# A change to a kernel

A Trainium2 kernel in raw Bass. Each change is traced through the code before it is run; then its result is given, and at the end why.

## The inputs

From the reference program:

~~~python
D_MODEL = 1024
BATCH = 1
SEQ = 256
DEPTH = 2
N_EVEN = (DEPTH + 1) // 2
N_ODD = DEPTH // 2
A_WIDTH = D_MODEL // 2
A_HEADS = 4
A_HEAD_DIM = A_WIDTH // A_HEADS
MLSTM_CHUNK = 128
CONV_WIDTH = 5
B_WIDTH = D_MODEL - A_WIDTH
B_GROUPS = 4
B_GROUP_DIM = B_WIDTH // B_GROUPS
SGU_CHUNK = 128
AB_IN = 4 * A_WIDTH + 4 * A_HEADS + 2 * B_WIDTH
C_HEADS = 16
C_NOPE = 64
C_ROPE = 32
C_V = 64
Q_LORA = 384
KV_LORA = 256
C_IN = Q_LORA + KV_LORA + C_ROPE
ROPE_BASE = 10000.0
Q_BLOCK = 128
D_FF = 4 * D_MODEL
EPS = 1e-6
DEPTH_2 = 1
N_HEADS = 16
HEAD_DIM = D_MODEL // N_HEADS
N_MIXERS = 2
CHUNK = 64
LEFT_CHUNKS = 8
BAND = (LEFT_CHUNKS + 1) * CHUNK
REL_CLIP = 128
N_REL = (CHUNK - 1) + REL_CLIP + 1
D_FF_2 = int(math.ceil(D_MODEL * 8 / 3 / 256) * 256)
N_A_LAYERS = (DEPTH_2 + N_MIXERS - 1) // N_MIXERS
RMS_EPS = 1e-6
_drawn_inputs = setup_inputs
def setup_inputs(seed=0):
    out = dict(first_inputs(seed))
    for name, value in second_inputs(seed + 1).items():
        if name != "x":
            out[name + "_2"] = value
    return out
def setup_inputs(seed=0):
    import zlib
    import numpy as np
    out = dict(_drawn_inputs(seed))
    spreads = {}
    factors = {'ab_norm': 2.903,
     'ab_head_g': 7.141,
     'ab_v_g': 7.022,
     'ab_bs': 7.614,
     'c_norm': 8.0,
     'c_q_g': 8.0,
     'c_kv_g': 8.0,
     'g_pre_mix_2': 3.263,
     'g_post_mix_2': 3.514,
     'g_pre_ffn_2': 3.67,
     'g_post_ffn_2': 4.847}
    for name, (base, spread) in spreads.items():
        noise = np.random.default_rng([zlib.crc32(name.encode()), seed]).standard_normal(out[name].shape)
        drawn = base * np.exp(spread * noise) if base else spread * noise
        out[name] = __import__('jax').numpy.asarray(drawn.astype(out[name].dtype))
    for name, factor in factors.items():
        out[name] = (out[name] * factor).astype(out[name].dtype)
    return out
~~~

## The kernel

This version passes the check below. Parts that the changes do not touch are left out, as marked.

~~~python
import math
from contextlib import ExitStack
import concourse.bass as bass
import numpy as np
from concourse import mybir
F32 = mybir.dt.float32
F32R = mybir.dt.float32r
I32 = mybir.dt.int32
ALU = mybir.AluOpType
ACT = mybir.ActivationFunctionType
AX = mybir.AxisListType
P = 128
D = 1024
KB = D // P
S = 256
TB = S // P
PIECE = 2048
RING = 3
EPS = 1e-6
NEG = -1.0e30
A_W, A_H, A_D, TAPS = 512, 4, 128, 5
PAD = (TAPS - 1) // 2
B_W, B_G = 512, 4
C_H, C_NOPE, C_ROPE, C_V = 16, 64, 32, 64
C_QK = C_NOPE + C_ROPE
# ... lines 26 to 28 left out
CH = 256
D_FF = 4096
FC = D_FF // CH
H2, HD2, CHUNK = 16, 64, 64
# ... lines 33 to 37 left out
P_QK, P_VA, P_VB, P_U, P_OA, P_AOUT = 0, 4, 6, 8, 10, 12
# ... lines 39 to 41 left out
P_UKV = P_UQ + 3
P_COUT = P_UKV + 2
P_FFN1 = P_COUT + 4
P_V2 = P_FFN1 + 2 * FC
P_QK2 = P_V2 + 4
P_O2 = P_QK2 + 8
P_GLU = P_O2 + 4
PIECES = P_GLU + 3 * GC
# ... lines 50 to 55 stand in the diff
VECS = 69 + TAPS * KB
JOBS = {}
for _name, _n, _w in [("ab0", 1, D), ("ab1", 1, D), ("vb", 8, 128), ("ha", 8, 128), ("ffn00", 1, D), ("ffn01", 1, D),
                      ("c0", 1, D), ("c1", 1, D), ("cq0", 1, Q_LORA), ("ckv0", 1, KV_LORA),
# ... lines 60 to 62 left out
    JOBS[_name] = (sum(v[1] for v in JOBS.values()), _n, _w)
JOB_AT = {name: i for i, name in enumerate(JOBS)}
SS_ACT = ["ab0", "ab1", "ffn00", "ffn01", "c0", "c1", "cq0", "ckv0", "cq1", "ckv1", "ffn10", "ffn11", "fin0", "fin1",
          "pre0", "pre1", "pm0", "pm1", "glu0", "glu1", "pf0", "pf1"]
# ... lines 67 to 73 stand in the diff
PI_2 = float(np.float32(round((TWO_PI - PI_1) * 2 ** 20) / 2 ** 20))
PI_3 = TWO_PI - PI_1 - PI_2
ROUND = 1.5 * 2.0 ** 23
PI_IN = 3.1415925
def build(nc, d, out):
    ctx = ExitStack()
    with ctx:
        def sb(name, shape, dt=F32):
            return ctx.enter_context(nc.sbuf_tensor(name, shape, dt))
        def sem(name):
            return ctx.enter_context(nc.semaphore(name))
        psum = ctx.enter_context(nc.psum_tensor("psum", [P, 8, 512], F32))
# ... lines 86 to 89 left out
        xn = sb("xn", [P, TB, D])
        h_hi = sb("h_hi", [P, KB, S], F32R)
        h_lo = sb("h_lo", [P, KB, S], F32R)
# ... lines 93 to 95 left out
        g_hi = sb("g_hi", [P, 3, 2 * S], F32R)
        g_lo = sb("g_lo", [P, 3, 2 * S], F32R)
# ... lines 98 to 109 left out
        n_stat = sum(v[1] for v in JOBS.values())
# ... lines 111 to 120 left out
        rel_t = sb("rel_t", [H2, N_REL])
# ... lines 122 to 174 left out
        qfT = cc(C_H, S)
        v_tok = cc(TB, D)
        prob = cc(2, 2 * S)
        probT = cc(2, 2 * S)
# ... lines 179 to 181 left out
        nmax = cc(2, C_H)
        psm = cc(2, C_H)
        pinv = cc(2, C_H)
# ... lines 185 to 189 left out
        v2 = c2(TB, D)
        s2 = c2(2, 3 * P)
        prob2 = c2(2, 3 * P)
        probT2 = c2(2, 3 * P)
        nmax2 = c2(2, H2)
        psm2 = c2(2, H2)
        pinv2 = c2(2, H2)
# ... lines 197 to 232 left out
        xn_ready = sem("xn_ready")
        turned = sem("turned")
        h_hi_ready = sem("h_hi_ready")
        h_lo_ready = sem("h_lo_ready")
# ... lines 237 to 283 left out
        evac_vc1 = sem("evac_vc1")
        evac_q = sem("evac_q")
# ... lines 286 to 293 stand in the diff
        w_in = d["ab_w_in"][0].rearrange("(k p) n -> p k n", p=P)
        w_uv0 = 4 * A_W + 4 * A_H
        def rows_of(w, k0, k1):
            return w.rearrange("(k p) n -> p k n", p=P)[:, k0:k1, :]
        def cols_of(w, k0, k1, c0, c1):
            return w.rearrange("(k p) n -> p k n", p=P)[:, k0:k1, c0:c1]
# ... lines 300 to 303 left out
        for first, c0 in ((P_VA, 1024), (P_OA, 1536), (P_U, w_uv0), (P_VB, w_uv0 + B_W)):
            for j in range(2):
                SRC[first + j] = cols_of(ab_w, 4 * j, 4 * j + 4, c0, c0 + 512)
        for first, w in ((P_AOUT, d["ab_w_out"][0]), (P_COUT, d["c_w_out"][0]), (P_O2, d["w_o_2"][0])):
            for j in range(4):
                rows = PAIRS[T_AMIX][j] if first == P_AOUT else j
                SRC[first + j] = rows_of(w, 2 * rows, 2 * rows + 2)
        for j, (k0, k1) in enumerate(((0, 3), (3, 6), (6, 8))):
            SRC[P_CIN + j] = rows_of(c_w, k0, k1)
# ... lines 313 to 316 left out
        for j in range(8):
            c0 = (j % 2) * D + (j // 2) * CH
            SRC[P_QK2 + j] = cols_of(qkv, 0, KB, c0, c0 + CH)
# ... lines 320 to 326 left out
        def part(t, n, a):
            w = width(n)
            return t[:, n % RING, 0:w].rearrange("p (a b) -> p a b", a=a)
        def views(n, t, is_raw):
# ... lines 331 to 335 left out
            else:
                w = w.rearrange("p (k v h e) -> p v k h e", k=2, h=8, v=2)
# ... lines 338 to 343 stand in the diff
            c = VEC[name] + i
            return cols[:, c:c + 1]
        def gain(t, k):
            if t == T_AB:
                return col("ab_norm", k)
            if t == T_AMIX:
# ... lines 350 to 354 left out
            if t == T_LAT:
# ... lines 356 to 376 left out
        def _(sp):
# ... lines 378 to 434 left out
            for tb in range(TB):
                for half in range(2):
                    cs = slice(half * 512, (half + 1) * 512)
# ... lines 438 to 441 left out
        def _(pool):
            steps = [0]
            def step(ins):
                steps[0] += 1
                ins.then_inc(pool_step, 1)
                pool.wait_ge(pool_step, steps[0])
# ... lines 448 to 453 left out
            def rms(name):
                c0, n, w = JOBS[name]
# ... lines 456 to 459 left out
                step(pool.tensor_scalar(msq[:, c0:c0 + n], ssq[:, c0:c0 + n], 1.0 / w, EPS, ALU.mult, ALU.add))
                power = mone[:, :] if name in SQUARED else mhalf[:, 0:n]
                pool.tensor_tensor(rstd[:, c0:c0 + n], msq[:, c0:c0 + n], power, ALU.pow)\
# ... lines 463 to 476 left out
            pool.dma_start(rel_dram.ap(), rel_ext[:, :].unsqueeze(1).to_broadcast([H2, P, EXT])).then_inc(rel_stored, 16)
            for name in ("ffn00", "ffn01", "c0", "c1", "cq0", "ckv0", "cq1", "ckv1"):
                rms(name)
            pool.wait_ge(krT_ready, 1)
            pool.tensor_copy(kfT[C_NOPE:C_QK, 0:C_H, :],
# ... lines 482 to 488 stand in the diff
                    pool.dma_start(fin_row, d["final_norm"].partition_broadcast(P)).then_inc(rows2_loaded, 16)
                    pool.dma_start(pm_row, d["g_post_mix_2"][0].partition_broadcast(P)).then_inc(rows2_loaded, 16)
# ... lines 491 to 497 left out
        def _(act):
            steps = [0]
            def step(ins):
                steps[0] += 1
                ins.then_inc(act_step, 1)
                act.wait_ge(act_step, steps[0])
            def hi(n):
                if n >= PIECES:
                    return
                act.wait_ge(arrived[n % RING], 16 * (n // RING + 1))
                if n >= RING:
                    act.wait_ge(piece_used, n - RING + 1)
                for dst, src in zip(views(n, w_hi, False), views(n, raw, True)):
                    ins = act.activation(dst, src, ACT.Copy)
                ins.then_inc(hi_ready, 1)
            def hi_loop(n0, i):
                slot = n0 % RING
                act.wait_ge(arrived[slot], 16 * (n0 // RING + 1) + 32 * i)
                act.wait_ge(piece_used, n0 - RING + 1 + 6 * i)
                act.activation(w_hi[:, slot, :], raw[:, slot, :], ACT.Copy).then_inc(hi_ready, 1)
# ... lines 518 to 529 stand in the diff
                    act.wait_ge(ss_act, sums[0])
                sums[0] += 1
                act.activation(junk[:, 0:src.shape[-1]], src, ACT.Square, scale=scale,
# ... lines 533 to 537 left out
            def row_out(n, b):
                act.wait_ge(row_spread, n + 1)
                act.activation(r_row[:, :], bank(b)[:, 0:S], ACT.Copy).then_inc(row_ready, 1)
# ... lines 541 to 546 left out
            act.activation(cols[:, 0:KB], bank(0)[:, 0:KB], ACT.Copy).then_inc(cols_ready, 1)
            act.wait_ge(cols_ready, 1)
            turn(T_AB)
            act.wait_ge(arrived[0], 16)
            for c in range(2):
                cs = slice(c * PIECE // 2, (c + 1) * PIECE // 2)
                act.activation(w_hi[:, 0, cs], raw[:, 0, cs], ACT.Copy).then_inc((hi_half, hi_ready)[c], 1)
            act.wait_ge(gw_loaded, 16)
            act.activation(gw_hi[:, :, :], gw_raw[:, :, :], ACT.Copy).then_inc(gw_hi_ready, 1)
# ... lines 556 to 558 left out
            hi(1)
            hi(2)
            act.wait_ge(vecs_turned, 2)
            act.activation(wsT[:, :, :], bank(1).rearrange("p (g t) -> p g t", g=B_G), ACT.Copy)
            act.activation(cols[:, KB:], bank(3)[:, KB:VECS], ACT.Copy).then_inc(cols_ready, 1)
# ... lines 564 to 572 left out
            for j in range(4):
                hi(P_QK + j + RING)
            act.wait_ge(rstd_ready, JOB_AT["ab1"] + 1)
            hi(P_VA + RING)
# ... lines 577 to 585 left out
            act.activation(a_col[:, :, :], tc[:, 0], ACT.Copy).then_inc(gcols_ready, 1)
# ... lines 587 to 597 left out
            def decay_of(u):
# ... lines 599 to 604 left out
                at = back * A_H + h
# ... lines 606 to 633 left out
            def ffn(first, hb, t, jobs, x_at):
# ... lines 635 to 637 left out
                def hidden(c, r, n_w1):
# ... lines 639 to 643 left out
                    act.activation(g_hi[:, r, :], g_act[:, r, :], ACT.Square).then_inc(g_hi_ready, 1)
                hidden(0, 0, first)
                hi(first + RING)
                def chunk(c, j, i):
                    n = first + 1 + 2 * j
                    hidden(c + 1, (j + 1) % 3, n + 6 * i)
                    if isinstance(i, int):
                        hi(n + 6 * i + RING)
                        hi(n + 6 * i + 1 + RING)
# ... lines 653 to 661 left out
            turn(T_C)
            hi(P_CIN + RING - 1)
            squares_x(("c0", "c1"), X_AT["c"])
            act.wait_ge(rstd_ready, JOB_AT["c1"] + 1)
            for j in range(2):
                hi(P_CIN + j + RING)
            for tb in range(TB):
# ... lines 669 to 672 left out
                for name, c0, w in (("cq", 0, Q_LORA), ("ckv", Q_LORA, KV_LORA)):
                    squares(bank(2 * tb, 2)[:, c0:c0 + w], JOBS[f"{name}{tb}"][0], rs(f"c{tb}"))
            turn(T_LAT)
            hi(P_CIN + 2 + RING)
            for j in range(3):
                act.wait_ge(piece_used, P_UQ + j + 1)
                for tb in range(TB):
                    ins = act.activation(q_tok[:, tb, j * 512:(j + 1) * 512], bank(2 * j + tb), ACT.Copy,
                                         scale=float(C_QK) ** -0.5)
                ins.then_inc(evac_q, 1)
                if j == 0:
                    act.wait_ge(krr_turned, 1)
                    act.activation(krT[C_NOPE:C_QK, :], psum[C_NOPE:C_QK, 7, 0:S], ACT.Copy).then_inc(krT_ready, 1)
                hi(P_UQ + j + RING)
            for j in range(2):
                act.wait_ge(piece_used, P_UKV + j + 1)
                act.activation(kfT[0:C_NOPE, 8 * j:8 * j + 8:2, :],
                               bank((6, 2)[j], 2)[0:C_NOPE, :].rearrange("p (h t) -> p h t", h=4), ACT.Copy)\
                    .then_inc(evac_k, 1)
            act.wait_ge(evac_q, 3)
            for half in range(TB):
                ins = act.activation(v_tok[:, half, 512:], bank(4 + half), ACT.Copy)
            ins.then_inc(evac_vc1, 1)
            for n in range(1, 8, 2):
                act.wait_ge(qf_turned, n + 1)
                act.activation(qfT[0:C_QK, 2 * n:2 * n + 2, :],
# ... lines 699 to 714 stand in the diff
            hi(P_V2 + RING - 1)
            squares_x(("fin0", "fin1"), X_AT["fin"])
            hi(P_V2 + RING)
            squares_x(("pre0", "pre1"), X_AT["pre"])
            row_out(1, 5)
            for n in range(2):
                act.wait_ge(piece_used, P_V2 + 2 * n + 2)
                act.wait_ge(r_both_ready, 1)
                for tb in range(TB):
                    act.activation(v2[:, tb, n * 512:(n + 1) * 512], bank(2 * n + tb), ACT.Copy,
                                   scale=r_both[:, tb:tb + 1]).then_inc(evac_v2, 1)
                hi(P_V2 + 2 * n + 1 + RING)
                if n == 0:
                    hi(P_V2 + 2 + RING)
            def copy_pt(h):
                act.wait_ge(at_pt[1], h + 1)
                if h >= 2:
                    act.wait_ge(at_pv[1], h - 1)
                act.activation(probT2[:, h % 2, :], bank(4 + h % 2)[:, 0:3 * P], ACT.Copy).then_inc(at_ptsb[1], 1)
            def exp2(h):
                act.wait_ge(at_max[1], h + 1)
                if h >= 2:
                    act.wait_ge(at_pt[1], h - 1)
                for qb, (c0, c1) in enumerate(((0, P), (P, 3 * P))):
                    ins = act.activation(prob2[:, h % 2, c0:c1], s2[:, h % 2, c0:c1], ACT.Exp, scale=-1.0,
# ... lines 740 to 758 stand in the diff
                for tb in range(TB):
                    if tb == 0:
                        act.wait_ge(acc_half, stage + 1)
# ... lines 762 to 765 left out
            turn(T_GLU)
            hi(P_GLU + RING - 1)
# ... lines 768 to 773 left out
            def glu_hi(c, r):
                act.wait_ge(mul_out, hb + c + 1)
                act.activation(g_hi[:, r, :], g_mul[:, r, :], ACT.Copy).then_inc(g_hi_ready, 1)
            silu_glu(0, 0)
            hi(first + RING)
            glu_hi(0, 0)
            hi(first + 1 + RING)
            def glu_chunk(c, j, i):
                n = first + 2 + 3 * j
                silu_glu(c + 1, (j + 1) % 2)
                ahead = hi if isinstance(i, int) else hi_loop
# ... lines 785 to 799 left out
        def _(dve):
            steps = [0]
            def step(ins):
                steps[0] += 1
                ins.then_inc(dve_step, 1)
                dve.wait_ge(dve_step, steps[0])
            def lo(n):
                if n >= PIECES:
                    return
                dve.wait_ge(hi_ready, n + 1)
                for dst, src, high in zip(views(n, w_lo, False), views(n, raw, True), views(n, w_hi, False)):
                    ins = dve.tensor_tensor(dst, src, high, ALU.subtract)
                ins.then_inc(lo_ready, 1)
# ... lines 813 to 817 left out
            def turn(t, *part_of):
                part_of = part_of or (None,)
                for at, q in list(enumerate(PAIRS[t]))[slice(*part_of)]:
                    dve.wait_ge(h_hi_ready, t_base(t) + at + 1)
                    for k in range(2 * q, min(2 * q + 2, T_BLOCKS[t])):
                        g = gain(t, k)
                        ins = dve.scalar_tensor_tensor(
                            out=h_lo[:, k, :], in0=bank(4 + q)[:, (k % 2) * S:(k % 2 + 1) * S],
                            scalar=1.0 if g is None else g, in1=h_hi[:, k, :], op0=ALU.mult, op1=ALU.subtract)
                    ins.then_inc(h_lo_ready, 1)
# ... lines 828 to 832 left out
            def acc_wait(stage, last, tb):
                if tb == 0:
                    dve.wait_ge(acc_half, stage + 1)
                else:
                    dve.wait_ge(piece_used, last + 1)
            def residual(stage, last, jobs=None):
                for tb in range(TB):
                    if jobs:
                        rs_wait(jobs[tb])
                    acc_wait(stage, last, tb)
# ... lines 843 to 862 left out
            dve.tensor_tensor(gw_lo[:, :, :], gw_raw[:, :, :], gw_hi[:, :, :], ALU.subtract).then_inc(gw_ready, 1)
# ... lines 864 to 888 left out
            def qk_out(j):
                dve.wait_ge(piece_used, P_QK + j + 1)
                b0 = 2 * QK_ORDER[j]
                dve.tensor_tensor(qk_pad[:, b0:b0 + 2, PAD:PAD + S],
                                  bank(QK_ORDER[j]).rearrange("p (b t) -> p b t", b=2),
                                  r_row[:, :].unsqueeze(1).to_broadcast([P, 2, S]), ALU.mult).then_inc(evac_qk, 1)
# ... lines 895 to 918 left out
            rows = bank(6, 2)[0:A_H, :].rearrange("p (d q t) -> p d q t", d=2, q=2)
# ... lines 920 to 944 left out
            c0 = JOBS["vb"][0]
            dve.tensor_reduce(ssq[:, c0:c0 + 8], sq_g, AX.X, ALU.add).then_inc(ss_dve, 1)
# ... lines 947 to 957 left out
            def unit_out(u):
# ... lines 959 to 961 left out
                at = back * A_H + h
# ... lines 963 to 1008 left out
            dve.tensor_reduce(ssq[:, c1:c1 + 8], sq_g, AX.X, ALU.add).then_inc(ss_dve, 1)
# ... lines 1010 to 1013 left out
            for tb in range(TB):
                dve.tensor_tensor(xn[:, tb, 0:A_W], hsum[:, tb, :], oa[:, tb, :], ALU.mult).then_inc(xn_ready, 1)
# ... lines 1016 to 1023 left out
            dve.tensor_copy(rel_ext[:, n1:EXT], rel_t[:, 0:1].to_broadcast([H2, EXT - n1])).then_inc(rel_built, 1)
# ... lines 1025 to 1042 left out
            def ffn(first, hb, t, jobs, stage):
                turn(t)
                lo(first + RING - 1)
                def hidden(c, r):
# ... lines 1047 to 1050 left out
                    dve.tensor_tensor(g_lo[:, r, :], g_mul[:, r, :], g_hi[:, r, :], ALU.subtract)\
                        .then_inc(g_lo_ready, 1)
                hidden(0, 0)
                lo(first + RING)
                def chunk(c, j, i):
                    n = first + 1 + 2 * j
                    hidden(c + 1, (j + 1) % 3)
                    if isinstance(i, int):
                        lo(n + 6 * i + RING)
                        lo(n + 6 * i + 1 + RING)
# ... lines 1061 to 1068 left out
                residual(stage, first + 2 * FC - 1, jobs)
            ffn(P_FFN0, 0, T_FFN0, ("ffn00", "ffn01"), 1)
            dve.memset(krr[:, :, 0:C_NOPE], 0.0).then_inc(krr_zero, 1)
            turn(T_C)
            for j in range(-1, 2):
                lo(P_CIN + j + RING)
            def rope(first, second, out_lo, out_hi, cos, sin, t):
# ... lines 1076 to 1079 left out
                dve.tensor_tensor(out_lo, t[0], t[1], ALU.subtract)
                return dve.tensor_tensor(out_hi, t[2], t[3], ALU.add)
            kr = psum[:, :, :].rearrange("p (t b) c -> p t (b c)", b=2)[:, 0:TB, Q_LORA + KV_LORA:C_IN]
            for tb in range(TB):
                rs_wait(f"ckv{tb}")
                for name, c0, w in (("cq", 0, Q_LORA), ("ckv", Q_LORA, KV_LORA)):
                    ins = dve.tensor_scalar(xn[:, tb, c0:c0 + w], bank(2 * tb, 2)[:, c0:c0 + w], rs(f"c{tb}"),
                                            rs(f"{name}{tb}"), ALU.mult, ALU.mult)
                ins.then_inc(xn_ready, 1)
# ... lines 1089 to 1091 left out
            rope(krs[:, :, 0:HALF], krs[:, :, HALF:], krr[:, :, C_NOPE:C_NOPE + HALF], krr[:, :, C_NOPE + HALF:],
                 trig[:, 0], trig[:, 1], rk).then_inc(krr_ready, 1)
            turn(T_LAT)
# ... lines 1095 to 1101 stand in the diff
            for tb in range(TB):
                rope(qv[:, tb, :, C_NOPE:C_NOPE + HALF], qv[:, tb, :, C_NOPE + HALF:],
                     qv[:, tb, :, C_NOPE:C_NOPE + HALF], qv[:, tb, :, C_NOPE + HALF:],
                     cs[0][:, tb], cs[1][:, tb], [t[:, tb] for t in rp]).then_inc(q_roped, 1)
            for j in range(2):
                if j == 0:
                    dve.wait_ge(piece_used, P_UKV + j + 1)
                    for half in range(TB):
                        ins = dve.tensor_copy(v_tok[:, half, j * 512:(j + 1) * 512], bank((0, 4)[j] + half))
# ... lines 1111 to 1114 left out
                if j == 0:
                    lo(P_UQ + 2 + RING)
            for n in range(0, 8, 2):
                dve.wait_ge(qf_turned, n + 1)
# ... lines 1119 to 1153 stand in the diff
            turn(T_2)
            lo(P_V2 + RING - 1)
            dve.wait_ge(rows2_loaded, 48)
            for tb in range(TB):
                rs_wait(f"fin{tb}")
                for half in range(2):
                    cs = slice(half * 512, (half + 1) * 512)
# ... lines 1161 to 1163 left out
            c0, c1 = JOBS["fin0"][0], JOBS["pre0"][0]
            dve.tensor_tensor(r_both[:, :], rstd[:, c0:c0 + TB], rstd[:, c1:c1 + TB], ALU.mult)\
# ... lines 1166 to 1168 left out
            for j in range(4):
                lo(P_V2 + j + RING)
            dve.wait_ge(bias_ready, 1)
            dve.wait_ge(row_ready, 2)
            def bias_max(h):
                dve.wait_ge(at_s[1], h + 1)
                if h >= 2:
                    dve.wait_ge(at_exp[1], h - 1)
                for qb, (c0, c1, k0) in enumerate(((0, P, P), (P, 3 * P, 0))):
                    ins = dve.tensor_tensor_reduce(s2[:, h % 2, c0:c1], bank(2 + h % 2)[:, c0:c1],
# ... lines 1179 to 1187 stand in the diff
                                         scalar=1.0 if j % 2 else float(HD2) ** -0.5,
                                         in1=r_row[:, :].unsqueeze(1).to_broadcast([P, 2, S]),
# ... lines 1190 to 1203 stand in the diff
                for tb in range(TB):
# ... lines 1205 to 1211 stand in the diff
                        dve.scalar_tensor_tensor(out=x[:, tb, cs], in0=xn[:, tb, cs], scalar=rs(jobs[tb]),
                                                 in1=x[:, tb, cs], op0=ALU.mult, op1=ALU.add).then_inc(x_ready, 1)
            post_norm(("pm0", "pm1"), (1.0, 1.0), pm_row)
            turn(T_GLU)
            lo(P_GLU + RING - 1)
# ... lines 1217 to 1219 left out
            def glu_scale(c, r, n_gate):
                dve.wait_ge(piece_used, n_gate + 1)
                dve.tensor_tensor(g_act[:, r, :].rearrange("p (f t) -> p f t", f=2),
                                  bank(4 + 2 * r).rearrange("p (f t) -> p f t", f=2),
                                  r_row[:, :].unsqueeze(1).to_broadcast([P, 2, S]), ALU.mult).then_inc(gate_scaled, 1)
# ... lines 1225 to 1228 left out
            def glu_lo(c, r):
                dve.wait_ge(g_hi_ready, hb + c + 1)
                dve.tensor_tensor(g_lo[:, r, :], g_mul[:, r, :], g_hi[:, r, :], ALU.subtract).then_inc(g_lo_ready, 1)
            dve.wait_ge(row_ready, 3)
            glu_scale(0, 0, first)
            lo(first + RING)
            glu_mul(0, 0, first + 1)
            glu_lo(0, 0)
            lo(first + 1 + RING)
            def glu_chunk(c, j, i):
                n = first + 2 + 3 * j
                r = (j + 1) % 2
                ahead = lo if isinstance(i, int) else lo_loop
# ... lines 1242 to 1258 left out
        def _(pe):
            def product(dst, stat, mov, first, last):
# ... lines 1261 to 1269 stand in the diff
            def turn(t, x_at=None, parts=None):
                n = T_BLOCKS[t]
                if x_at is not None:
                    parts = [(tb, 4 * g, 4 * g + 4, 2 * tb + g + 1) for tb in range(TB) for g in range(2)]
                elif parts is None:
                    parts = [(tb, 0, n, tb + 1) for tb in range(TB)]
                for tb, k0, k1, count in parts:
                    if t == T_AB:
                        pe.wait_ge(x_loaded[tb], 16)
                    elif x_at is not None:
                        pe.wait_ge(x_ready, x_at + count)
                    elif count is None:
                        pe.wait_ge(sgu_read, 2)
                    else:
                        pe.wait_ge(xn_ready, XN_AT[t] + count)
                    for k in range(k0, k1):
                        at = (k % 2) * S + tb * P
                        ins = pe.transpose(bank(4 + k // 2)[:, at:at + P],
# ... lines 1288 to 1294 stand in the diff
                wh = w_hi[:, slot, :].rearrange("p (k c) -> p k c", k=KB)
                wl = w_lo[:, slot, :].rearrange("p (k c) -> p k c", k=KB)
                f = i // 2
                for k in range((i % 2) * KB // 2, (i % 2 + 1) * KB // 2):
                    if first_use and f == 0 and k % 2 == 0:
                        h_wait(t, k)
                    ins = product(bank(b)[:, f * S:(f + 1) * S],
                                  (wh[:, k, f * P:(f + 1) * P], wl[:, k, f * P:(f + 1) * P]),
                                  h_block(k), k == 0, k == KB - 1)
# ... lines 1304 to 1308 left out
            def moving_slice(first, j, banks, i, t=None):
                if i == 0:
                    split(first + j)
                wh, wl = part(w_hi, first + j, 4), part(w_lo, first + j, 4)
# ... lines 1313 to 1315 left out
                for k in (2 * (i % 2), 2 * (i % 2) + 1):
                    ins = product(bank(banks[tb]), h_block(4 * j + k, tb), (wh[:, k, :], wl[:, k, :]),
# ... lines 1318 to 1320 left out
            def moving(first, banks, t=None):
                for j in range(2):
                    for i in range(4):
                        moving_slice(first, j, banks, i, t)
            def out_piece(act_of, n_slot, first, last, between=None):
                wh = w_hi[:, n_slot, :].rearrange("p (k c) -> p k c", k=2)
                wl = w_lo[:, n_slot, :].rearrange("p (k c) -> p k c", k=2)
                for tb in range(TB):
                    for k in range(2):
                        for h in range(2):
                            ins = product(bank(2 * tb + h), act_of(k, tb),
                                          (wh[:, k, h * 512:(h + 1) * 512], wl[:, k, h * 512:(h + 1) * 512]),
                                          first and k == 0, last and k == 1)
                    if last and tb == 0:
                        ins.then_inc(acc_half, 1)
                    if between and tb == 0:
                        between()
                ins.then_inc(piece_used, 1)
            def out_product(first, t, js=range(4), between=None):
                for j in js:
# ... lines 1341 to 1347 stand in the diff
                for tb in range(TB):
                    ins = pe.matmul(bank(b)[:, tb * P:(tb + 1) * P], ones[:, :], diag[:, tb, :], start=True, stop=True)
# ... lines 1350 to 1353 left out
            turn(T_AB, 0)
# ... lines 1355 to 1362 left out
            for tb in range(TB):
                for k in range(KB):
                    ins = product(bank(7)[:, 16 * tb:16 * tb + 16], h_block(k, tb), (gw_hi[:, k, :], gw_lo[:, k, :]),
# ... lines 1366 to 1380 left out
            for dq in range(4):
                for tb in range(TB):
                    at = dq * S + tb * P
                    src = gates[:, 2 * tb + dq // 2, (dq % 2) * A_H:(dq % 2 + 1) * A_H]
                    ins = pe.transpose(bank(6, 2)[0:A_H, at:at + P], src, ident[:, :])
# ... lines 1386 to 1390 left out
            for q, rows in enumerate((a_row, mt_row)):
                for tb in range(TB):
                    for back in range(2):
                        at = 16 * q + 8 * tb + A_H * back
# ... lines 1395 to 1524 left out
            for j in range(3):
# ... lines 1526 to 1528 left out
                for tb in range(TB):
                    for k in range(3):
                        if j == 0 and tb == 0:
                            h_wait(T_LAT, k)
                        ins = product(bank(2 * j + tb), h_block(k, tb), (wh[:, k, :], wl[:, k, :]), k == 0, k == 2)
                ins.then_inc(piece_used, 1)
                if j == 0:
                    pe.wait_ge(krr_ready, 1)
                    pe.wait_ge(krr_zero, 1)
                    for tb in range(TB):
                        ins = pe.transpose(psum[0:C_QK, 7, tb * P:(tb + 1) * P], krr[:, tb, :], ident[:, :])
                    ins.then_inc(krr_turned, 1)
            h_wait(T_LAT, 4)
            pe.wait_ge(krT_ready, 1)
            for j in range(2):
                n = P_UKV + j
                split(n)
                wh, wl = part(w_hi, n, 2), part(w_lo, n, 2)
                pe.wait_ge(evac_q, j + 1)
                for pair in range(4):
                    hs = slice(pair * P, (pair + 1) * P)
                    for k in range(2):
                        product(bank((6, 2)[j], 2)[:, pair * S:(pair + 1) * S],
                                (wh[:, k, hs], wl[:, k, hs]), h_block(3 + k), k == 0, k == 1)
                if j == 1:
                    pe.wait_ge(evac_q, 3)
                for tb in range(TB):
                    for k in range(2):
                        ins = product(bank((0, 4)[j] + tb), h_block(3 + k, tb), (wh[:, k, 512:], wl[:, k, 512:]),
# ... lines 1558 to 1562 left out
            for n in range(8):
# ... lines 1564 to 1568 left out
                for i in range(2):
                    h = 2 * n + i
                    for tb in range(TB):
                        at = i * S + tb * P
                        ins = pe.transpose(bank((6, 7, 0, 1)[n % 4])[0:C_QK, at:at + P],
                                           q_tok[:, tb, h * C_QK:(h + 1) * C_QK], ident[:, :])
# ... lines 1575 to 1577 left out
            pe.wait_ge(evac_vc1, 1)
            pe.wait_ge(kfT_rope, 1)
            def c_scores(h):
# ... lines 1581 to 1614 stand in the diff
            moving(P_V2, (0, 1), T_2)
            moving_slice(P_V2 + 2, 0, (2, 3), 0)
# ... lines 1617 to 1621 left out
            def scores2(h):
                if h % 4 == 0:
                    pe.wait_ge(evac_qk2, h // 2 + 2)
                if h == 0:
                    pe.wait_ge(evac_v2, 4)
                if h >= 2:
                    pe.wait_ge(at_max[1], h - 1)
                rows = slice(HD2 * (h % 2), HD2 * (h % 2 + 1))
                for qb, (c0, c1) in enumerate(((0, P), (P, 3 * P))):
                    ins = pe.matmul(bank(2 + h % 2)[:, c0:c1], qT2[rows, h // 2, qb * P:(qb + 1) * P],
# ... lines 1632 to 1638 stand in the diff
                    ins = pe.transpose(bank(4 + h % 2)[:, b * P:(b + 1) * P], prob2[:, h % 2, b * P:(b + 1) * P],
                                       ident[:, :])
# ... lines 1641 to 1660 stand in the diff
                    pe.wait_ge(evac_qk2, j - 1)
                for i in range(4):
# ... lines 1663 to 1671 stand in the diff
            def gate_up(c, r, n0, i):
                split(n0 + 6 * i)
# ... lines 1674 to 1686 left out
            def glu_down(c, r, n0, i, start, stop):
                split(n0 + 6 * i)
                pe.wait_ge(g_lo_ready, hb + c + 1)
                out_piece(lambda k, tb: (g_hi[:, r, k * S + tb * P:k * S + (tb + 1) * P],
                                         g_lo[:, r, k * S + tb * P:k * S + (tb + 1) * P]), n0 % RING, start, stop)
# ... lines 1692 to 1721 left out
~~~

## The check

Each version is built for the chip and then run in the instruction-level simulator with its race detector on. The run must end, and the outputs must be finite and agree with the reference within bounds. A version can fail by a data race, a semaphore race, a deadlock, NaN or inf, wrong values, a read of memory that it has not written, or a refusal by the build. The simulator fills memory that was never written with NaN and refuses most reads of bytes that still belong to an earlier tile.

## Change 1, to the kernel above

~~~diff
--- before.py
+++ after.py
@@ -50,6 +50,8 @@
 QK_ORDER = (0, 2, 1, 3)
 T_AB, T_AMIX, T_FFN0, T_C, T_LAT, T_CMIX, T_FFN1, T_2, T_2MIX, T_GLU = range(10)
 T_BANKS = [4, 4, 4, 4, 3, 4, 4, 4, 4, 4]
+DIRECT = (T_CMIX, T_2MIX)
+OUT2 = (0, 1, 6, 7)
 T_BLOCKS = [8, 8, 8, 8, 5, 8, 8, 8, 8, 8]
 VEC = {"ab_norm": 0, "ab_head_g": 8, "ab_bs": 12, "c_norm": 16, "c_q_g": 24, "c_kv_g": 27,
        "ffn_norm": 29, "g_pre_mix_2": 45, "g_pre_ffn_2": 53, "final_norm": 61, "ab_conv": 69}
@@ -67,7 +69,7 @@
 SQUARED = ("ffn00", "ffn01", "ffn10", "ffn11")
 SS_DVE = ["vb", "ha"]
 X_AT = {"ffn0": 0, "c": 4, "ffn1": 8, "fin": 12, "pre": 16, "glu": 20, "out": 24}
-XN_AT = {T_AMIX: 0, T_LAT: 2, T_CMIX: 4, T_2MIX: 8}
+XN_AT = {T_AMIX: 0, T_LAT: 2}
 PAIRS = {t: (2, 3, 0, 1) if t == T_AMIX else tuple(range(T_BANKS[t])) for t in range(len(T_BANKS))}
 TWO_PI = 2 * math.pi
 PI_1 = 6.28125
@@ -286,8 +288,9 @@
         q_roped = sem("q_roped")
         qf_turned = sem("qf_turned")
         qf_ready = sem("qf_ready")
-        at_s, at_max, at_exp, at_pt, at_ptsb, at_pv = [
-            [sem(f"{n}{i}") for i in range(2)] for n in ("scores", "maxed", "exped", "pturned", "pcopied", "pv")]
+        at_s, at_max, at_exp, at_norm, at_pt, at_ptsb, at_pv = [
+            [sem(f"{n}{i}") for i in range(2)]
+            for n in ("scores", "maxed", "exped", "normed", "pturned", "pcopied", "pv")]
         evac_qk2 = sem("evac_qk2")
         evac_v2 = sem("evac_v2")
         bias_ready = sem("bias_ready")
@@ -338,6 +341,12 @@
             return [w[:, 0], w[:, 1]]
         def t_base(t):
             return sum(T_BANKS[:t])
+        def turned_base(t):
+            return sum(T_BANKS[s] for s in range(t) if s not in DIRECT)
+        def mix_part(t, q, h, g):
+            if t == T_2MIX and q < 3:
+                return g[:, q, :]
+            return h[:, 2 * q:2 * q + 2, :].rearrange("p k s -> p (k s)")
         def bank(b, n=1):
             return psum[:, b:b + n, :].rearrange("p b c -> p (b c)")
         def col(name, i):
@@ -482,7 +491,7 @@
                              krT[C_NOPE:C_QK, :].unsqueeze(1).to_broadcast([C_ROPE, C_H, S])).then_inc(kfT_rope, 1)
             for name in ("ffn10", "ffn11", "fin0", "fin1", "pre0", "pre1"):
                 if name == "ffn10":
-                    pool.wait_ge(turned, t_base(T_CMIX) + T_BANKS[T_CMIX])
+                    pool.wait_ge(at_pv[0], C_H)
                     pool.wait_ge(rel_stored, 16)
                     pool.dma_start(bias2[:, :, :], bass.AP(rel_dram, P - 1, [[EXT - 1, P], [P * EXT, H2], [1, S]]))\
                         .then_inc(bias_loaded, 16)
@@ -518,12 +527,15 @@
             def turn(t, *part_of):
                 part_of = part_of or (None,)
                 for at, q in list(enumerate(PAIRS[t]))[slice(*part_of)]:
-                    act.wait_ge(turned, t_base(t) + at + 1)
+                    act.wait_ge(turned, turned_base(t) + at + 1)
                     for k in range(2 * q, min(2 * q + 2, T_BLOCKS[t])):
                         g = gain(t, k)
                         ins = act.activation(h_hi[:, k, :], bank(4 + q)[:, (k % 2) * S:(k % 2 + 1) * S], ACT.Copy,
                                              scale=1.0 if g is None else g)
                     ins.then_inc(h_hi_ready, 1)
+            def mix_hi(t, q, pv, b):
+                act.wait_ge(pv, 4 * q + 4)
+                act.activation(mix_part(t, q, h_hi, g_hi), bank(b), ACT.Copy).then_inc(h_hi_ready, 1)
             sums = [0]
             def squares(src, c, scale=1.0):
                 if sums[0]:
@@ -699,16 +711,30 @@
                                bank((6, 7, 0, 1)[n % 4])[0:C_QK, :].rearrange("p (h t) -> p h t", h=2), ACT.Copy)\
                     .then_inc(qf_ready, 1)
             act.activation(exp_warm[:, :], mone[:, :], ACT.Exp)
-            for h in range(C_H):
+            def exp_c(h):
                 act.wait_ge(at_max[0], h + 1)
                 if h >= 2:
                     act.wait_ge(at_pt[0], h - 1)
                 for qb in range(2):
-                    ins = act.activation(prob[:, h % 2, qb * S:(qb + 1) * S], bank(4 + h % 2)[:, qb * S:(qb + 1) * S],
+                    ins = act.activation(prob[:, h % 2, qb * S:(qb + 1) * S], bank(h % 2)[:, qb * S:(qb + 1) * S],
                                          ACT.Exp, bias=nmax[:, qb, h:h + 1], accum_out=psm[:, qb, h:h + 1])
                 ins.then_inc(at_exp[0], 1)
-            turn(T_CMIX)
-            for j in range(-2, 3):
+            def copy_pc(h):
+                act.wait_ge(at_pt[0], h + 1)
+                if h >= 2:
+                    act.wait_ge(at_pv[0], h - 1)
+                act.activation(probT[:, h % 2, :], bank(2 + h % 2), ACT.Copy).then_inc(at_ptsb[0], 1)
+            for i in range(C_H + 2):
+                if i < C_H:
+                    exp_c(i)
+                if i >= 2:
+                    copy_pc(i - 2)
+                if i == 3:
+                    hi(P_COUT + 1)
+                if i % 4 == 3 and i >= 7:
+                    mix_hi(T_CMIX, (i - 7) // 4, at_pv[0], 4 + (i - 7) // 4)
+            mix_hi(T_CMIX, 3, at_pv[0], 7)
+            for j in range(-1, 3):
                 hi(P_COUT + j + RING)
             ffn(P_FFN1, FC, T_FFN1, ("ffn10", "ffn11"), X_AT["ffn1"])
             turn(T_2)
@@ -740,19 +766,22 @@
                                          bias=nmax2[:, qb, h:h + 1], accum_out=psm2[:, qb, h:h + 1])
                 ins.then_inc(at_exp[1], 1)
             for j in range(8):
-                if j >= 2:
-                    exp2(2 * j - 4)
-                    if j > 2:
-                        copy_pt(2 * j - 5)
-                    exp2(2 * j - 3)
-                    copy_pt(2 * j - 4)
+                for h in (2 * j - 4, 2 * j - 3):
+                    if h >= 0:
+                        exp2(h)
+                    if h >= 2:
+                        copy_pt(h - 2)
+                if j in (5, 7):
+                    mix_hi(T_2MIX, (j - 5) // 2, at_pv[1], OUT2[(j - 5) // 2])
                 if j < 7:
                     hi(P_QK2 + j + RING)
-            for h in range(12, H2):
-                exp2(h)
-                copy_pt(h - 1)
-            copy_pt(H2 - 1)
-            turn(T_2MIX)
+            for h in range(12, H2 + 2):
+                if h < H2:
+                    exp2(h)
+                copy_pt(h - 2)
+                if h == 15:
+                    mix_hi(T_2MIX, 2, at_pv[1], OUT2[2])
+            mix_hi(T_2MIX, 3, at_pv[1], OUT2[3])
             for j in range(-1, 3):
                 hi(P_O2 + j + RING)
             def squares_acc(stage, last, jobs, pre):
@@ -1095,7 +1124,7 @@
             lo(P_CIN + 2 + RING)
             for j in range(2):
                 lo(P_UQ + j + RING)
-            dve.wait_ge(turned, t_base(T_LAT) + 3)
+            dve.wait_ge(turned, turned_base(T_LAT) + 3)
             qv = q_tok[:, :, :].rearrange("p t (h e) -> p t h e", h=C_H)
             cs = [trig[:, i].unsqueeze(2).to_broadcast([P, TB, C_H, HALF]) for i in range(2)]
             dve.wait_ge(evac_q, 3)
@@ -1119,35 +1148,32 @@
                 dve.tensor_copy(qfT[0:C_QK, 2 * n:2 * n + 2, :],
                                 bank((6, 7, 0, 1)[n % 4])[0:C_QK, :].rearrange("p (h t) -> p h t", h=2))\
                     .then_inc(evac_k2, 1)
-            def pt_out(h):
-                dve.wait_ge(at_pt[0], h + 1)
-                if h >= 2:
-                    dve.wait_ge(at_pv[0], h - 1)
-                dve.tensor_copy(probT[:, h % 2, :], bank(6 + h % 2)).then_inc(at_ptsb[0], 1)
+            def mix_lo(t, q, b):
+                dve.wait_ge(h_hi_ready, t_base(t) + q + 1)
+                dve.tensor_tensor(mix_part(t, q, h_lo, g_lo), bank(b), mix_part(t, q, h_hi, g_hi), ALU.subtract)\
+                    .then_inc(h_lo_ready, 1)
             def head_max(h):
                 dve.wait_ge(at_s[0], h + 1)
-                dve.tensor_reduce(nmax[:, :, h], bank(4 + h % 2).rearrange("p (q k) -> p q k", q=2), AX.X, ALU.max,
+                dve.tensor_reduce(nmax[:, :, h], bank(h % 2).rearrange("p (q k) -> p q k", q=2), AX.X, ALU.max,
                                   negate=True).then_inc(at_max[0], 1)
-            def mixed(g, banks, hd, sums, inv, exped, pv):
-                hs = slice(8 * g, 8 * g + 8)
-                dve.wait_ge(exped, 8 * g + 8)
-                step(dve.reciprocal(inv[:, :, hs], sums[:, :, hs]))
-                dve.wait_ge(pv, 8 * g + 8)
-                for qb in range(TB):
-                    dve.tensor_tensor(xn[:, qb, g * 512:(g + 1) * 512].rearrange("p (h e) -> p h e", h=8),
-                                      bank(banks[qb]).rearrange("p (h e) -> p h e", h=8),
-                                      inv[:, qb, hs].unsqueeze(2).to_broadcast([P, 8, hd]), ALU.mult)\
-                        .then_inc(xn_ready, 1)
-            for h in range(C_H + 1):
-                if h < C_H:
-                    head_max(h)
-                if h >= 1:
-                    pt_out(h - 1)
-                if h == 10:
-                    mixed(0, (0, 2), C_V, psm, pinv, at_exp[0], at_pv[0])
-            mixed(1, (1, 3), C_V, psm, pinv, at_exp[0], at_pv[0])
-            turn(T_CMIX)
-            for j in range(-2, 3):
+            def normalise(h, layer, sums, inv, parts):
+                dve.wait_ge(at_exp[layer], h + 1)
+                step(dve.reciprocal(inv[:, :, h:h + 1], sums[:, :, h:h + 1]))
+                for qb, part in enumerate(parts):
+                    ins = dve.tensor_scalar(part, part, inv[:, qb, h:h + 1], None, ALU.mult)
+                ins.then_inc(at_norm[layer], 1)
+            for i in range(C_H + 1):
+                if i < C_H:
+                    head_max(i)
+                if i >= 1:
+                    h = i - 1
+                    normalise(h, 0, psm, pinv, [prob[:, h % 2, qb * S:(qb + 1) * S] for qb in range(2)])
+                if i == 3:
+                    lo(P_COUT + 1)
+                if i % 4 == 3 and i >= 7:
+                    mix_lo(T_CMIX, (i - 7) // 4, 4 + (i - 7) // 4)
+            mix_lo(T_CMIX, 3, 7)
+            for j in range(-1, 3):
                 lo(P_COUT + j + RING)
             residual(2, P_COUT + 3)
             ffn(P_FFN1, FC, T_FFN1, ("ffn10", "ffn11"), 3)
@@ -1179,9 +1205,13 @@
                                                    bias2[:, h, k0:S], -1.0, -NEG, ALU.add, ALU.min,
                                                    nmax2[:, qb, h:h + 1])
                 ins.then_inc(at_max[1], 1)
+            def normalise2(h):
+                normalise(h, 1, psm2, pinv2, [prob2[:, h % 2, 0:P], prob2[:, h % 2, P:3 * P]])
             for j in range(8):
                 if j >= 2:
                     bias_max(2 * j - 4)
+                    if j > 2:
+                        normalise2(2 * j - 5)
                 dve.wait_ge(piece_used, P_QK2 + j + 1)
                 dst = (kT2 if j % 2 else qT2)[:, 2 * (j // 2):2 * (j // 2) + 2, :]
                 dve.scalar_tensor_tensor(out=dst, in0=bank(6 + j % 2).rearrange("p (b t) -> p b t", b=2),
@@ -1190,14 +1220,17 @@
                                          op0=ALU.mult, op1=ALU.mult).then_inc(evac_qk2, 1)
                 if j >= 2:
                     bias_max(2 * j - 3)
-                if 2 * j - 3 == 9:
-                    mixed(0, (0, 1), HD2, psm2, pinv2, at_exp[1], at_pv[1])
+                    normalise2(2 * j - 4)
+                if j in (5, 7):
+                    mix_lo(T_2MIX, (j - 5) // 2, OUT2[(j - 5) // 2])
                 if j < 7:
                     lo(P_QK2 + j + RING)
-            for h in range(12, H2):
-                bias_max(h)
-            mixed(1, (0, 1), HD2, psm2, pinv2, at_exp[1], at_pv[1])
-            turn(T_2MIX)
+            for h in range(12, H2 + 1):
+                if h < H2:
+                    bias_max(h)
+                normalise2(h - 1)
+            mix_lo(T_2MIX, 2, OUT2[2])
+            mix_lo(T_2MIX, 3, OUT2[3])
             for j in range(-1, 3):
                 lo(P_O2 + j + RING)
             def post_norm(jobs, pre, row):
@@ -1205,7 +1238,6 @@
                     dve.wait_ge(ss_act, SS_ACT.index(jobs[tb]) + 1)
                     step(dve.scalar_tensor_tensor(out=xn[:, tb, :], in0=bank(2 * tb, 2), scalar=pre[tb],
                                                   in1=row, op0=ALU.mult, op1=ALU.mult))
-                for tb in range(TB):
                     rs_wait(jobs[tb])
                     for half in range(2):
                         cs = slice(half * 512, (half + 1) * 512)
@@ -1261,9 +1293,12 @@
                 pe.matmul(dst, stat[0], mov[0], start=first, stop=False)
                 pe.matmul(dst, stat[0], mov[1], start=False, stop=False)
                 return pe.matmul(dst, stat[1], mov[0], start=False, stop=last)
-            def h_block(k, tb=None):
+            def h_block(k, tb=None, t=None):
                 if tb is None:
                     return h_hi[:, k, :], h_lo[:, k, :]
+                if t == T_2MIX:
+                    at = (k % 2) * S + tb * P
+                    return [mix_part(t, k // 2, a, b)[:, at:at + P] for a, b in ((h_hi, g_hi), (h_lo, g_lo))]
                 return h_hi[:, k, tb * P:(tb + 1) * P], h_lo[:, k, tb * P:(tb + 1) * P]
             def split(n):
                 pe.wait_ge(lo_ready, n + 1)
@@ -1288,7 +1323,6 @@
                                            (x if x_at is not None else xn)[:, tb, k * P:(k + 1) * P], ident[:, :])
                         if tb == TB - 1 and (k % 2 or k == n - 1):
                             ins.then_inc(turned, 1)
-            by_groups = [(tb, 4 * g, 4 * g + 4, 2 * g + tb + 1) for g in range(2) for tb in range(TB)]
             def h_wait(t, k):
                 pe.wait_ge(h_lo_ready, t_base(t) + PAIRS[t].index(k // 2) + 1)
             def stationary_slice(slot, t, b, i, first_use=False):
@@ -1341,7 +1375,7 @@
                     k0 = 2 * PAIRS[t][j]
                     split(first + j)
                     h_wait(t, k0)
-                    out_piece(lambda k, tb: h_block(k0 + k, tb), (first + j) % RING, j == 0, j == 3,
+                    out_piece(lambda k, tb: h_block(k0 + k, tb, t), (first + j) % RING, j == 0, j == 3,
                               between if j == js[-1] else None)
             def spread_row(n, b):
                 pe.wait_ge(diag_ready, 2 * n + 2)
@@ -1581,34 +1615,32 @@
                 if h >= 2:
                     pe.wait_ge(at_exp[0], h - 1)
                 for qb in range(2):
-                    ins = pe.matmul(bank(4 + h % 2)[:, qb * S:(qb + 1) * S], qfT[0:C_QK, h, qb * P:(qb + 1) * P],
+                    ins = pe.matmul(bank(h % 2)[:, qb * S:(qb + 1) * S], qfT[0:C_QK, h, qb * P:(qb + 1) * P],
                                     kfT[0:C_QK, h, :], start=True, stop=True)
                 ins.then_inc(at_s[0], 1)
             def c_turn(h):
-                pe.wait_ge(at_exp[0], h + 1)
+                pe.wait_ge(at_norm[0], h + 1)
                 if h >= 2:
                     pe.wait_ge(at_ptsb[0], h - 1)
                 for kb in range(2):
                     for qb in range(2):
                         at = kb * S + qb * P
-                        ins = pe.transpose(bank(6 + h % 2)[:, at:at + P],
+                        ins = pe.transpose(bank(2 + h % 2)[:, at:at + P],
                                            prob[:, h % 2, qb * S + kb * P:qb * S + (kb + 1) * P], ident[:, :])
                 ins.then_inc(at_pt[0], 1)
             def c_pv(h):
                 pe.wait_ge(at_ptsb[0], h + 1)
-                for qb in range(2):
-                    for kb in range(2):
-                        ins = pe.matmul(bank(2 * qb, 2)[:, h * C_V:(h + 1) * C_V],
-                                        probT[:, h % 2, kb * S + qb * P:kb * S + (qb + 1) * P],
-                                        v_tok[:, kb, h * C_V:(h + 1) * C_V], start=kb == 0, stop=kb == 1)
+                rows, c0 = slice(C_V * (h % 2), C_V * (h % 2 + 1)), (h // 2 % 2) * S
+                for kb in range(2):
+                    ins = pe.matmul(psum[rows, 4 + h // 4, c0:c0 + S], v_tok[:, kb, h * C_V:(h + 1) * C_V],
+                                    probT[:, h % 2, kb * S:(kb + 1) * S], start=kb == 0, stop=kb == 1)
                 ins.then_inc(at_pv[0], 1)
             def pipeline(n, *stages):
                 for i in range(n + len(stages) - 1):
                     for lag, stage in enumerate(stages):
-                        if 0 <= i - lag < n:
+                        if stage and 0 <= i - lag < n:
                             stage(i - lag)
-            pipeline(C_H, c_scores, c_turn, c_pv)
-            turn(T_CMIX, parts=by_groups)
+            pipeline(C_H, c_scores, None, c_turn, c_pv)
             out_product(P_COUT, T_CMIX)
             ffn(P_FFN1, FC, T_FFN1, X_AT["ffn1"])
             turn(T_2, X_AT["fin"])
@@ -1632,7 +1664,7 @@
                                     kT2[rows, h // 2, 0:c1 - c0], start=True, stop=True)
                 ins.then_inc(at_s[1], 1)
             def turn2(h):
-                pe.wait_ge(at_exp[1], h + 1)
+                pe.wait_ge(at_norm[1], h + 1)
                 if h >= 2:
                     pe.wait_ge(at_ptsb[1], h - 1)
                 for b in range(3):
@@ -1641,20 +1673,20 @@
                 ins.then_inc(at_pt[1], 1)
             def pv2(h):
                 pe.wait_ge(at_ptsb[1], h + 1)
-                if h == 8:
-                    pe.wait_ge(xn_ready, XN_AT[T_2MIX] + 2)
-                for qb, blocks in enumerate((((0, 0),), ((1, 0), (2, 1)))):
-                    for b, kb in blocks:
-                        ins = pe.matmul(bank(qb)[:, (h % 8) * HD2:(h % 8 + 1) * HD2], probT2[:, h % 2, b * P:(b + 1) * P],
-                                        v2[:, kb, h * HD2:(h + 1) * HD2], start=kb == 0, stop=kb == qb)
-                ins.then_inc(at_pv[1], 1)
+                if h >= 8 and h % 4 == 0:
+                    pe.wait_ge(evac_qk2, 7 + (h - 8) // 4)
+                rows, c0 = slice(HD2 * (h % 2), HD2 * (h % 2 + 1)), (h // 2 % 2) * S
+                out_h = psum[rows, OUT2[h // 4], c0:c0 + S]
+                pe.matmul(out_h, v2[:, 0, h * HD2:(h + 1) * HD2], probT2[:, h % 2, 0:S], start=True, stop=False)
+                pe.matmul(out_h[:, P:S], v2[:, 1, h * HD2:(h + 1) * HD2], probT2[:, h % 2, S:3 * P],
+                          start=False, stop=True).then_inc(at_pv[1], 1)
             def step2(i):
                 if i < H2:
                     scores2(i)
-                if 0 <= i - 1 < H2:
-                    turn2(i - 1)
                 if 0 <= i - 2 < H2:
-                    pv2(i - 2)
+                    turn2(i - 2)
+                if 0 <= i - 3 < H2:
+                    pv2(i - 3)
             for j in range(8):
                 split(P_QK2 + j)
                 if j >= 2:
@@ -1663,9 +1695,8 @@
                     stationary_slice((P_QK2 + j) % RING, T_2, 6 + j % 2, i)
                     if j >= 2 and i % 2:
                         step2(2 * (j - 2) + i // 2)
-            for i in range(12, H2 + 2):
+            for i in range(12, H2 + 3):
                 step2(i)
-            turn(T_2MIX, parts=by_groups)
             out_product(P_O2, T_2MIX)
             turn(T_GLU, X_AT["glu"])
             hb, first = 2 * FC, P_GLU
~~~

### Trace

**Step 1. The hunks, in order.**
- `DIRECT`, `OUT2` are new. `XN_AT` loses T_CMIX and T_2MIX.
- A semaphore pair `at_norm` is added.
- `turned_base` and `mix_part` are new; for T_2MIX with q<3, `mix_part` uses `g_hi`/`g_lo`.
- Pool waits `at_pv[0]` at 16 instead of `turned`.
- ACT: `turn` uses `turned_base`; new `mix_hi`. Attention 1 reads scores from banks 0/1 and copies transposes from banks 2/3; attention 2 is reordered.
- DVE: new `mix_lo`, `normalise`, `normalise2`; `mixed` and `pt_out` go. `post_norm` merges two loops.
- PE: `h_block` takes `t`. Scores 1 go to banks 0/1, transposes to 2/3, PV to 4..7. PV 2 goes to banks 0, 1, 6, 7. Both products become transposed, turns lag by 2, and the two `turn(...parts=by_groups)` calls go.

**Step 2. Counters.** `turned` loses 4 increments at T_CMIX and 4 at T_2MIX, and `turned_base` skips exactly those. At T_LAT nothing is skipped before it, so the DVE wait `turned_base(T_LAT) + 3` is unchanged. `h_hi_ready` and `h_lo_ready` still get 4 each from `mix_hi` and `mix_lo`, so `t_base(t) + q + 1` fits `h_wait`. The last printed `xn_ready` user is T_LAT, whose base stays 2.

**Step 3. Does the new layout match what `out_product` reads?** `c_pv(h)` writes rows 64·(h%2), bank 4+h//4, columns 256·(h//2 % 2). For h=0 that is rows 0–63, columns 0–255; h=7 gives rows 64–127, bank 5, columns 256–511; h=15 gives the same corner of bank 7. Feature h·64+e is block h//2, partition 64·(h%2)+e, so bank 4+q holds blocks 2q and 2q+1. `mix_part` flattens `h_hi[:, 2q:2q+2, :]` to [128, 512] in the same order. T_2MIX takes `[(k % 2) * S + tb * P]` from `mix_part(t, k // 2, ...)`: the same arrangement. The index closes.

**Step 4. Operands of the new products.** Stationary `v_tok[:, kb, 64 columns]` is K=128, M=64; moving `probT[:, slot, kb*S:(kb+1)*S]` is 256 queries, since `c_turn` places block (kb, qb) at `kb*S + qb*P`. Output starts at partition 0 or 64, which the Trainium skill's TensorE page allows as column tiles. For layer 2, blocks are b0=(q0,k0), b1=(q1,k0), b2=(q1,k1): `probT2[0:S]` is key block 0 for both query blocks, and `S:3P` is key block 1 for q1 only. The second matmul targets `out_h[:, P:S]`, as the causal split requires.

**Step 5. Can a `start=True` damage a sibling head?** The PSUM page says it clears bits, not data, over bank × written quadrants. Head 2 starts in head 0's quadrants, but head 0's pair of matmuls is finished by then; head 1 uses quadrants 2 and 3. No group is open across another's start. In layer 2, columns 0..127 get no `stop` matmul, and the same page says `last_mm` has no effect. Numbers survive.

**Step 6. Attention 1, waits.** PE trip i does scores(i), turn(i-2), pv(i-3).
- First trips: scores 0 and 1 go free, scores(2) waits `at_exp` 1, and turn(0) waits `at_norm` 1, from DVE trip 1 after exp 0.
- Middle: ACT trip 7 does exp(7), needing `at_pt` 6 from turn(5) in PE trip 7, which needs norm(5) of DVE trip 6. It then does copy(5) and `mix_hi` 0, needing pv(3) of PE trip 6 and copy(3) of ACT trip 5. DVE trip 7 does max(7), norm(6), `mix_lo` 0; all of these precede.
- Last: ACT trip 15 waits pv 12, issued in PE trip 14; DVE trip 15's `mix_lo` 2 waits on it, and norm(15) follows. Exp(15) comes before `mix_hi` 2, so norm(15) can go, then turn(15), copy(15), pv(15), `mix_hi` 3.

No cycle.

**Step 7. Slot reuse.** exp(h) overwrites `prob` slot h%2 after `at_pt` h-1, meaning turn(h-2) is complete, and turn(h-2) itself waited for the in-place scaling. `inv` is read after `step(dve.reciprocal(...))`, which closes the same-engine hazard that the VectorE page warns of. `copy_pc(h)` waits pv(h-2) before rewriting `probT`.

**Step 8. Bank entry for attention 1.** Scores(0) writes bank 0 and scores(1) bank 1, last used by query transposes n=6 (DVE copies) and n=7 (ACT copies). `c_scores` has no such wait for h<2; the lines before `evac_vc1` are left out. They must at least order the `qfT` reads, and two lines seem to remain after the transposes' increment, but their counts are unseen. This stays the one open place. Banks 2/3 (`kfT` evacuation) are first written by turn(0), after norm(0), hence after all earlier DVE copies and, through exp(0), the ACT ones. Banks 4/5 have `evac_vc1`, and pv(8) and pv(12) follow the same chain for 6/7.

**Step 9. Attention 2, waits.**
- First: j=2 on DVE does max 0, evacuation 2, max 1, norm 0; j=3 does max 2, norm 1, evacuation 3, max 3, norm 2. PE step 2 at j=3 needs norm 0.
- Middle: PE step 6 at j=5 does scores 6, turn 4 (norm 4 from j=4) and pv 3 (copy 3, ACT j=4). Then `mix_hi` 0 follows copy 5, which needs turn 5 in step 7 with norm 5, placed before evacuation 5.
- End: norms 9, 10 at j=7, then 11..15; copies 10..15 at h=12..17. `mix_hi` 2 after copy 13 needs pv 11 of step 14; DVE reaches `mix_lo` 2 only after norm 15.

The order closes.

**Step 10. Banks 6/7 and 0..3 in layer 2.** pv(8), in step 11, writes bank 6 with `evac_qk2` 7, that is j=6 read; pv(12) writes bank 7 with 8. `out_product(P_O2)` writes banks 0..3 after waiting only for q=0, so could bank 1 still be unread? PE got past turn(15) with `at_norm` 16, and DVE issues `mix_lo` 1 at j=7, before norm(15) and its `step` wait. Banks 2/3 were read by max(14) and max(15), earlier than norm(15). Bank 1 is safe.

**Step 11. `g_hi`/`g_lo` as parking.** `h_hi` is still read by `stationary_slice` until j=7, and q 0..2 go to `g_*`, whose FFN1 readers ended earlier on PE. q=3 writes `h_hi` blocks 6, 7 after pv 16. Next writers, `glu_hi`/`glu_lo`, follow `turn(T_GLU)`, issued by PE after `out_product`. Allocation as separate `sb` tensors is printed.

**Step 12. The rest.** Pool's `at_pv[0]` 16 follows copy(15) and norm(15), so arena readers are done. `hi(P_COUT + 1)` waits for the first P_UKV piece, long used; pieces P_COUT+1..+5 keep their order. In `post_norm`, tb=0's update needs only pm0's sums and rstd, which do not depend on DVE's tb=1; the `xn` halves are disjoint. `tensor_scalar(..., inv, None, mult)` has a [P,1] fp32 scalar.

**Step 13. Weighing.** No printed line yields a cycle, a wrong index or an unordered overlap. The riskiest new access is scores(0)/(1) into banks 0/1 (step 8), whose ordering rests on unprinted waits; next is bank 1 under `out_product`, closed by `pe.wait_ge(at_norm[1], h + 1)`. The forecast is a pass, with a data race at step 8 as the main alternative.

Verdict before the run: it passes the check (chance of passing: 80 in 100).

### Result

The version passed the check.

## Why change 1 passed

A near version failed with a data race:

~~~text
PsumBankConflict: PSUM bank conflict (core 0): PE WRITE(psum) and the earlier DVE READ(psum) both use PSUM bank 0, partitions 0-31, and nothing orders them: the earlier instruction is DVE instruction #621 and engine PE is only synchronized with DVE instructions through #620.
Prior Instruction I-2542 : DVE TensorTensor wait:S[h_hi_ready]>=34 out=[dt.float32r@g_lo_set+1024:[[1536, 128], [1, 512]]] in=[dt.float32@psum_set:[[4096, 128], [1, 512]], dt.float32r@g_hi_set+1024:[[1536, 128], [1, 512]]] op=AluOpType.subtract  update:S[h_lo_ready]++1
[cut]
~~~

From that version to this one:

~~~diff
--- before.py
+++ after.py
@@ -52,4 +52,5 @@
 T_BANKS = [4, 4, 4, 4, 3, 4, 4, 4, 4, 4]
 DIRECT = (T_CMIX, T_2MIX)
+OUT2 = (0, 1, 6, 7)
 T_BLOCKS = [8, 8, 8, 8, 5, 8, 8, 8, 8, 8]
 VEC = {"ab_norm": 0, "ab_head_g": 8, "ab_bs": 12, "c_norm": 16, "c_q_g": 24, "c_kv_g": 27,
@@ -772,5 +773,5 @@
                         copy_pt(h - 2)
                 if j in (5, 7):
-                    mix_hi(T_2MIX, (j - 5) // 2, at_pv[1], (j - 5) // 2)
+                    mix_hi(T_2MIX, (j - 5) // 2, at_pv[1], OUT2[(j - 5) // 2])
                 if j < 7:
                     hi(P_QK2 + j + RING)
@@ -780,6 +781,6 @@
                 copy_pt(h - 2)
                 if h == 15:
-                    mix_hi(T_2MIX, 2, at_pv[1], 0)
-            mix_hi(T_2MIX, 3, at_pv[1], 1)
+                    mix_hi(T_2MIX, 2, at_pv[1], OUT2[2])
+            mix_hi(T_2MIX, 3, at_pv[1], OUT2[3])
             for j in range(-1, 3):
                 hi(P_O2 + j + RING)
@@ -1222,5 +1223,5 @@
                     normalise2(2 * j - 4)
                 if j in (5, 7):
-                    mix_lo(T_2MIX, (j - 5) // 2, (j - 5) // 2)
+                    mix_lo(T_2MIX, (j - 5) // 2, OUT2[(j - 5) // 2])
                 if j < 7:
                     lo(P_QK2 + j + RING)
@@ -1229,6 +1230,6 @@
                     bias_max(h)
                 normalise2(h - 1)
-            mix_lo(T_2MIX, 2, 0)
-            mix_lo(T_2MIX, 3, 1)
+            mix_lo(T_2MIX, 2, OUT2[2])
+            mix_lo(T_2MIX, 3, OUT2[3])
             for j in range(-1, 3):
                 lo(P_O2 + j + RING)
@@ -1674,7 +1675,7 @@
                 pe.wait_ge(at_ptsb[1], h + 1)
                 if h >= 8 and h % 4 == 0:
-                    pe.wait_ge(h_lo_ready, t_base(T_2MIX) + h // 4 - 1)
+                    pe.wait_ge(evac_qk2, 7 + (h - 8) // 4)
                 rows, c0 = slice(HD2 * (h % 2), HD2 * (h % 2 + 1)), (h // 2 % 2) * S
-                out_h = psum[rows, h // 4 % 2, c0:c0 + S]
+                out_h = psum[rows, OUT2[h // 4], c0:c0 + S]
                 pe.matmul(out_h, v2[:, 0, h * HD2:(h + 1) * HD2], probT2[:, h % 2, 0:S], start=True, stop=False)
                 pe.matmul(out_h[:, P:S], v2[:, 1, h * HD2:(h + 1) * HD2], probT2[:, h % 2, S:3 * P],
~~~

The easiest place to break is `out_product(P_O2, T_2MIX)`. It writes banks 0 to 3 from its first piece, but `h_wait(t, k0)` for that piece covers only q=0.

In the near version the outputs of heads 8 to 11 lay in bank 0, and `mix_lo(T_2MIX, 2, 0)` read them. The message shows that read: `h_hi_ready` at 34 is 31+2+1, and `g_lo_set+1024` is q=2. DVE #621 is issued right after head 15's scaling. The PE was synchronized only through #620, likely that scaling, by `pe.wait_ge(at_norm[1], h + 1)` in `turn2`. The PE write is cut from the message; it is likely the first product of `out_product`.

With `OUT2 = (0, 1, 6, 7)`, q=2 and q=3 lie in banks 6 and 7, which `out_product` does not write. Banks 0 and 1 are read by `mix_lo` at j=5 and j=7, ahead of head 15's scaling, so `at_norm` covers them. `pe.wait_ge(evac_qk2, 7 + (h - 8) // 4)` then guards banks 6 and 7 against the Q/K evacuations.

The deciding rule, no unordered access by two engines to one bank and quadrant, is in the message and the Trainium skill's PSUM page.

On a chip. No chip run of this version is shown, and a pass in the simulator leaves that open.

The trace in hindsight. The forecast was right. Step 10 decided it: it asked whether `out_product`, waiting only for q=0, meets an unread bank, and closed banks 1 to 3 by `at_norm` 16. It also gave the `evac_qk2` values 7 and 8 for banks 6 and 7. It did not spell out that q=2 and q=3 are safe because they lie outside banks 0 to 3.

Step 8 rested on left-out lines and a guess, "two lines seem to remain". The pass settles that doubt for this checker only.

To carry over. When accumulators are read in parts and the next product's first piece waits for only one part, list every bank that piece writes and check that each later part's reader is ordered before it or lies in another bank.
